# A change to a kernel

A Trainium2 kernel in Tile. Each change is traced through the code before it is run; then its result is given, and at the end why.

## The inputs

From the reference program:

~~~python
D_MODEL = 1024
BATCH = 1
SEQ = 1024
DEPTH = 1
DEC_BATCH = 8
DEC_SEQ = 4
PAST_LEN = 8192
PAGE_SIZE = 128
GM_WIDTH = D_MODEL
GM_GROUPS = 8
GM_GROUP_DIM = GM_WIDTH // GM_GROUPS
GM_CHUNK = 128
DN_HEADS = 8
DN_HEAD_DIM = D_MODEL // DN_HEADS
DN_WIDTH = DN_HEADS * DN_HEAD_DIM
DN_CONV = 4
DN_CHUNK = 64
D_FF = 2816
IN_COLS = 2 * GM_WIDTH + 4 * DN_WIDTH + 2 * DN_HEADS + 2 * D_MODEL
ALPHA = (2.0 * DEPTH) ** 0.25
BETA_INIT = (8.0 * DEPTH) ** -0.25
LN_EPS = 1e-5
RMS_EPS = 1e-6
kernel_name = 'hybrid_gmlp_gdn_macaron_deepnorm_step'
_first_inputs = setup_inputs
_narrow_inputs = setup_inputs
~~~

The reference program's inputs, by name, type and shape:

~~~text
x_prompt: float32 [1, 1024, 1024]
x_sample: float32 [8, 4, 1024]
state_conv: float32 [1, 8, 3, 3072]
state_ssm: float32 [1, 8, 8, 128, 128]
ffn1_w_up: float32 [1, 1024, 5632]
ffn1_w_down: float32 [1, 2816, 1024]
ln1_g: float32 [1, 1024]
ln1_b: float32 [1, 1024]
w_in: float32 [1, 1024, 8208]
b_in: float32 [1, 8208]
gm_v_g: float32 [1, 1024]
gm_v_b: float32 [1, 1024]
gm_w_s: float32 [1, 8, 128, 128]
gm_b_s: float32 [1, 8, 128]
dn_conv_w: float32 [1, 4, 3072]
dn_a_log: float32 [1, 8]
dn_dt_bias: float32 [1, 8]
dn_norm_w: float32 [1, 128]
w_branch_a: float32 [1, 1024, 1024]
w_branch_b: float32 [1, 1024, 1024]
w_out: float32 [1, 1024, 1024]
ln2_g: float32 [1, 1024]
ln2_b: float32 [1, 1024]
ffn2_w_up: float32 [1, 1024, 5632]
ffn2_w_down: float32 [1, 2816, 1024]
ln3_g: float32 [1, 1024]
ln3_b: float32 [1, 1024]
~~~

## The kernel

This version passes the check below. Parts that the changes do not touch are left out, as marked.

~~~python
import math
from collections import deque
from contextlib import ExitStack
import numpy as np
import concourse.bacc as bacc
import concourse.bass as bass
import concourse.tile as tile
from concourse import mybir
from concourse.bass_utils import run_bass_kernel_spmd
F32 = mybir.dt.float32
F32R = mybir.dt.float32r
I32 = mybir.dt.int32
# ... lines 13 to 17 left out
P = 128
NT = 1056
NP = 1024
NV = NP + 56
C = 352
NC = 3
ORD = (2, 0, 1)
LONE, PAIR = 2, (0, 1)
PRODS = (1, 5, 6, 2, 7, 3, 4)
KT = 8
NFF = 22
NH = 8
NCH = 8
ALPHA = 2.0 ** 0.25
# ... lines 32 to 39 stand in the diff
PLN = 0
PB = 48
PCW = PB + 64
PNW = PCW + 96
# ... lines 44 to 46 left out
def host_consts():
# ... lines 48 to 53 left out
    c[:, CM1:CM1 + P] = np.where(j < p, 0.0, -1e30)
    c[:, CM2:CM2 + P] = np.where(p <= j, 0.0, 1e30)
# ... lines 56 to 62 left out
    c[:32, CBM:CBM + 8] = s // 4 == np.arange(8)[None, :]
# ... lines 64 to 69 left out
def pack(inp):
    a = {n: np.asarray(v) for n, v in inp.items()}
    x = np.concatenate([a["x_prompt"].reshape(NP, 1024), a["x_sample"].reshape(32, 1024)], 0)
# ... lines 73 to 79 left out
    o = {"u": 0, "gv": 1024, "q": 2048, "k": 3072, "v": 4096, "z": 5120, "bd": 6144, "ga": 6160, "gb": 7184}
    order = ["k", "q", "v", "u", "ga", "gb", "z", "gv"]
# ... lines 82 to 88 left out
    prm = [fm(a[f"ln{i}_{s}"][0]) for i in (1, 2, 3) for s in "gb"]
# ... lines 90 to 101 left out
    d["cst"] = host_consts()
# ... lines 103 to 106 left out
def unpack(r):
# ... lines 108 to 111 left out
    cs = cv[:, :, 3:].reshape(24, P, 8, 3).transpose(2, 3, 0, 1).reshape(1, 8, 3, 3072)
# ... lines 113 to 115 left out
    return (c(y[:NP]).reshape(1, NP, 1024), c(y[NP:]).reshape(8, 4, 1024), c(cp), c(sp), c(cs), c(ss),
# ... lines 117 to 143 left out
class Act:
# ... lines 145 to 154 left out
    def hi(self, k, c, n=1):
        return self.tile("h", c)[:, k * C:(k + n) * C]
    def lo(self, k, c, n=1):
        return self.tile("l", c)[:, k * C:(k + n) * C]
class Stream:
    def __init__(self, k, specs):
        self.k, self.specs = k, specs
        self.raw, self.parts = {}, {}
        self.nd = self.ns = 0
    def load_to(self, n):
        while self.nd < min(n, len(self.specs)):
# ... lines 166 to 168 left out
            self.raw[self.nd] = t
            self.nd += 1
    def split_to(self, n, slack=2.0):
        k, nc = self.k, self.k.nc
        while self.ns < min(n, len(self.specs)):
            i = self.ns
            self.load_to(i + 1)
            k.cur = k.pet
            _, w, sc = self.specs[i]
            raw = self.raw.pop(i)
            if w == 128:
                self.ns += 1
                hl = k.row("wbd", F32R, 256).rearrange("p (k x) -> p k x", x=32)
                r3 = raw.rearrange("p (k x) -> p k x", x=16)
                nc.scalar.copy(hl[:, :, 0:16], r3)
                nc.vector.tensor_tensor(out=hl[:, :, 16:32], in0=r3, in1=hl[:, :, 0:16].bitcast(F32), op=ALU.subtract)
                self.parts[i] = hl
                continue
            hi = k.row(f"wh{i}", F32R, w)
# ... lines 188 to 194 stand in the diff
            self.parts[i] = (hi, lo)
            self.ns += 1
    def take(self, i):
        self.load_to(i + 1)
        return self.raw.pop(i)
    def first(self):
        hi, lo = self.k.row("wh0", F32R, 1024), self.k.row("wl0", F32R, 1024)
        self.parts[0] = (hi, lo)
        self.ns = 1
        return self.raw.pop(0), hi, lo
    def get(self, i):
        self.split_to(i + 1)
        return self.parts[i]
class Kern:
    def __init__(self, nc, tc, I, O, scratch=None):
        self.cur = 0.0
        self.nc, self.tc, self.I, self.O = Core(self, nc), tc, I, O
        self.dbg = scratch or {}
        self.pend = []
        self.lanes = {}
        self.pet = 0.0
# ... lines 216 to 222 stand in the diff
        return self.rows.tile([P, w], dt, name=f"{name}_{self.n}", tag="row")
    def small(self, name, w=C, dt=F32):
        self.n += 1
        return self.smalls.tile([P, w], dt, name=f"{name}_{self.n}", tag="sm")
    def tiny(self, name, w):
        self.n += 1
        return self.tinies.tile([P, w], F32, name=f"{name}_{self.n}", tag="ty")
# ... lines 230 to 241 left out
    def tt(self, out, in0, in1, op, slack=0.4):
        v, g = self.nc.vector, self.nc.gpsimd
        n = 1
        for d in out.shape[1:]:
            n *= d
        tv, tg = max(v.end, self.cur) + 0.1 + n * 1.04e-3, max(g.end, self.cur) + 0.12 + n * 2.2e-3
        (g if tg < tv + slack else v).tensor_tensor(out=out, in0=in0, in1=in1, op=op)
# ... lines 249 to 284 left out
    def drain(self, g):
        while True:
# ... lines 287 to 291 left out
    def drain_all(self):
        while self.lanes:
# ... lines 294 to 327 left out
    def unit_piece(self, ui, X, c, evac, fresh=False):
        hi, lo = self.st.get(ui)
        ps = self.ps()
        def mm():
            self.mm3(ps, lambda k: (hi[:, k * P:(k + 1) * P], lo[:, k * P:(k + 1) * P]),
                     lambda k: (X.hi(k, c), X.lo(k, c)), range(KT), fresh=fresh)
        self.piece(mm, lambda: evac(ps))
    def bd_piece(self, ui, X, c, evac):
        nc = self.nc
        w = self.st.get(ui)
        ps = self.ps()
        def mm():
            for k in range(KT):
                nc.tensor.matmul(ps[0:32, :C], w[:, k], X.hi(k, c), start=(k == 0), stop=False)
                nc.tensor.matmul(ps[0:16, :C], w[:, k, 0:16], X.lo(k, c), start=False, stop=(k == KT - 1))
# ... lines 343 to 355 left out
    def accv(self, f, c):
        return self.acc[f // 4][:, (f % 4) * NT + c * C:(f % 4) * NT + (c + 1) * C]
    def acc4(self, h, c):
        return self.acc[h].rearrange("p (k n) -> p k n", k=4)[:, :, c * C:(c + 1) * C]
    def sum_step(self, f, c):
        if f % 2 == 0 or f == 1:
            return
        if c == LONE and self.aside:
# ... lines 364 to 374 left out
    def ln_gen(self, c, which, emit):
        nc = self.nc
        v = nc.vector
        slack = SOON if which == 2 and c in PAIR else PAIRED if which == 0 and c in PAIR else ELSE
# ... lines 379 to 387 left out
        yield (self.sumend[c] + slack[0],)
# ... lines 389 to 393 left out
        mub = mu[:, :C].unsqueeze(1).to_broadcast([P, 2, C])
# ... lines 395 to 409 left out
        yield (self.cur + slack[1],)
# ... lines 411 to 415 left out
        y = self.tiny("vy", 3)
# ... lines 417 to 419 left out
        yield slack[2] + (0.0 if which == 2 and c in PAIR else 1.2)
        rs = self.ps("rs")
        for i, (o, n) in enumerate(((0, 128), (128, 128), (256, 96))):
            nc.tensor.matmul(rs[:, o:o + n], y[:, i:i + 1].to_broadcast([P, P]), self.ident[:, 128 - n:128], start=True, stop=True)
# ... lines 424 to 426 left out
        def scale(fs):
# ... lines 428 to 433 left out
        if not calm:
            scale(range(8))
# ... lines 436 to 448 left out
    def split_to(self, t):
        hi, lo, x = t
        self.nc.scalar.copy(hi, x)
        self.tt(lo, x, hi.bitcast(F32), ALU.subtract)
# ... lines 453 to 469 left out
    def ffn(self, base, X, c, wait, last, side, tail):
# ... lines 471 to 479 left out
        st = self.st
# ... lines 481 to 532 left out
        self.nc.scalar.activation(hh, u, AF.Copy, scale=0.25)
# ... lines 534 to 564 left out
    def sums_gen(self, T, ready, whole):
        nc = self.nc
        H4 = 4 * C
        v3 = lambda x: x.rearrange("p (k n) -> p k n", k=4)
        B = [[self.acc4(h, c) for c in PAIR] for h in range(2)]
# ... lines 570 to 576 left out
        def split(p, i, x):
            hi, lo = (v3(y)[:, i:i + 2] for y in T[p])
# ... lines 579 to 636 left out
    def prep(self, at, W, e):
        nc, st = self.nc, self.st
# ... lines 639 to 647 left out
        if kind == "down":
            def wd(j):
                raw = st.take(at["d", j])
                hi, lo = self.row(f"wh{j}", F32R, 1024), self.row(f"wl{j}", F32R, 1024)
# ... lines 652 to 656 left out
        A, S = {}, {}
        s_sum, s_lo = (0.7, 1.5) if e > 1 else (-1.0, -1.0)
        def load():
            for h, k in enumerate("ag"):
                raw = st.take(at[k, j])
# ... lines 662 to 666 left out
        def plain(p, h, k):
            hi, lo = room(p)
            nc.scalar.copy(hi, A[h, k])
            self.tt(lo, A[h, k], hi.bitcast(F32), ALU.subtract, s_lo)
        def halves(p, x):
            hi, lo = room(p)
            nc.scalar.copy(hi, x)
            self.tt(lo, x, hi.bitcast(F32), ALU.subtract, s_lo)
        def s0():
            load()
            r = self.row("st", F32, 1024)
            S[1], S[2] = r[:, 0:512], r[:, 512:1024]
            self.tt(S[1], A[1, 0], A[1, 1], ALU.add, s_sum)
            self.tt(S[2], S[1], A[0, 0], ALU.subtract, s_sum)
            self.tt(A[1, 0], A[0, 0], A[1, 0], ALU.subtract, s_sum)
# ... lines 682 to 686 left out
        def s3():
            plain(2, 0, 1)
            self.tt(A[0, 1], A[0, 1], S[2], ALU.subtract, s_sum)
        def s4():
            halves(7, A[1, 0])
        def s5():
            halves(3, A[0, 1])
# ... lines 694 to 696 left out
    def ffn_pair(self, at, W, T, need, last, tail, side):
        nc, st = self.nc, self.st
# ... lines 699 to 704 left out
        def up(j, done):
            H[j] = self.row(f"h{j}", F32R), self.ext[:, (8 + j % 4) * C:(9 + j % 4) * C]
            bank = {n: self.ps(n) for n in "AFB"}
            A, F, B = (bank[n][:, :C] for n in "AFB")
            p1, u2, f5 = (self.small(n) for n in ("p1", "u2", "f5"))
            t0, t1 = self.small("t0"), self.small("t1")
            def silu():
                (hh0, hl0), (hh1, hl1) = hidden(j, 0), hidden(j, 1)
                nc.scalar.activation(t1, u2, AF.Tanh, scale=0.5)
                v.tensor_tensor(out=t0, in0=t0, in1=A, op=ALU.mult)
                nc.scalar.activation(hh0, t0, AF.Copy, scale=0.25)
                v.scalar_tensor_tensor(out=t1, in0=t1, scalar=1.0, in1=u2, op0=ALU.add, op1=ALU.mult)
                v.tensor_tensor(out=t1, in0=t1, in1=f5, op=ALU.mult)
                v.scalar_tensor_tensor(out=hl0, in0=t0, scalar=0.25, in1=hh0.bitcast(F32), op0=ALU.mult, op1=ALU.subtract)
                self.quarter(hh1, hl1, t1)
            def e2():
                v.tensor_tensor(out=p1, in0=p1, in1=B, op=ALU.add)
            def e7():
                v.tensor_tensor(out=f5, in0=f5, in1=A, op=ALU.add)
                nc.scalar.activation(t0, p1, AF.Tanh, scale=0.5)
# ... lines 725 to 727 left out
            part = {1: (A, True, lambda: nc.scalar.copy(p1, A)), 5: (F, True, lambda: nc.scalar.copy(f5, F)),
                    6: (A, False, lambda: nc.scalar.copy(u2, A)), 2: (B, True, e2), 7: (A, False, e7), 3: (F, False, e3),
                    4: (A, False, silu)}
# ... lines 731 to 739 left out
        for e, (kind, js) in enumerate(ev):
# ... lines 741 to 746 left out
            if e + 2 < len(ev):
                k2, j2 = ev[e + 2]
                st.load_to(at["d" if k2 == "down" else "g", j2[-1]] + 1)
            def done():
                hold[0] += 1
                while nxt and (k - len(nxt) + 1) * n <= hold[0] * (k + 1):
                    nxt.popleft()()
            if kind == "up":
                up(js[0], done)
                if js[0] == NFF - 1:
                    self.flush()
                    st.ns = at["d", NFF - 1] + 1
# ... lines 759 to 771 left out
    def mix_specs(self):
        I = self.I
# ... lines 774 to 776 left out
        for kind, u0, js in (("k", 0, range(8)), ("q", 8, range(8)), ("v", 16, range(8)), ("z", 48, range(8)),
                             ("ga", 32, range(GA)), ("gv", 56, range(8)), ("ga", 32, range(GA, 8)), ("gb", 40, range(GB)), ("u", 24, range(8)),
                             ("gb", 40, range(GB, 8))):
# ... lines 780 to 790 left out
    def block(self, keys, X, evac, major=False, wait=None, done=None, start=None):
        st, at = self.st, self.at
        if major:
            st.split_to(at[keys[0]] + 2)
            for c in ORD:
                if wait:
                    wait(c)
                for i, key in enumerate(keys):
                    if c == ORD[0]:
                        st.split_to(at[key] + 2)
                        st.load_to(at[key] + 4)
                        if start:
                            start(key)
                    ev = lambda ps, key=key, c=c: evac(key, c, ps)
                    if key[0] == "bd":
                        self.bd_piece(at[key], X, c, ev)
                    else:
                        self.unit_piece(at[key], X, c, ev, fresh=(i == 0 and wait is not None))
                if done:
                    self.pend.append(lambda c=c: done(c))
        else:
            for key in keys:
                st.split_to(at[key] + 1)
                st.load_to(at[key] + 3)
                if start:
                    start(key)
                for c in ORD:
                    self.unit_piece(at[key], X, c, lambda ps, key=key, c=c: evac(key, c, ps))
                    if c == ORD[0]:
                        st.split_to(at[key] + 2)
                        st.load_to(at[key] + 4)
    def bias(self, u):
        return self.prm[:, PB + u:PB + u + 1]
    def bd_gen(self, bdf):
        nc, con = self.nc, self.const
# ... lines 826 to 838 left out
        def t3(name):
            return self.tiny(name, 72).rearrange("p (n x) -> p n x", x=8)
        t = t3("bt")
        nc.scalar.activation(t, b3[:, :, 0:8], AF.Tanh, scale=0.5)
        v.tensor_scalar(out=self.beta, in0=t, scalar1=0.5, scalar2=0.5, op0=ALU.mult, op1=ALU.add)
        xx = t3("xx")
        v.tensor_tensor(out=xx, in0=b3[:, :, 8:16], in1=self.rdt[:, 8:16].unsqueeze(1).to_broadcast([P, 9, 8]), op=ALU.add)
# ... lines 846 to 848 left out
        nc.scalar.activation(ex, ab, AF.Exp, scale=-1.0)
# ... lines 850 to 865 left out
        ea = self.tiny("ea", 8)
        nc.scalar.activation(ea, self.rdt[:, 0:8], AF.Exp)
        g = t3("g")
        v.scalar_tensor_tensor(out=g, in0=p, scalar=-1.0, in1=ea.unsqueeze(1).to_broadcast([P, 9, 8]), op0=ALU.mult, op1=ALU.mult)
        gs = self.tiny("gs", 64).rearrange("p (b h) -> p b h", b=8)
        v.tensor_tensor(out=gs[0:32], in0=g[0:32, 8:9, :].to_broadcast([32, 8, 8]),
                        in1=self.cst[0:32, CBM:CBM + 8].unsqueeze(2).to_broadcast([32, 8, 8]), op=ALU.mult)
        yield
        pg = self.ps("pg")
        gp = g[:, 0:8, :].rearrange("p n h -> p h n")
        gc = self.tiny("gc", 64)
        v.tensor_copy(gc.rearrange("p (h n) -> p h n", h=8), gp)
        mm = nc.tensor.matmul
        mm(pg[:, 0:64], self.umat, gc, start=True, stop=True)
        mm(pg[:, 64:128], self.ones, gc, start=True, stop=True)
        mm(pg[0:64, 128:136], self.cst[0:32, CU4:CU4 + 64], g[0:32, 8, :], start=True, stop=True)
        mm(pg[0:32, 136:144], self.cst[0:32, CO4:CO4 + 32], g[0:32, 8, :], start=True, stop=True)
# ... lines 883 to 888 stand in the diff
        v.tensor_tensor(out=dl, in0=tot, in1=self.Gt, op=ALU.subtract)
        nc.scalar.activation(self.eGl, dl, AF.Exp)
        nc.scalar.activation(self.eTot, tot, AF.Exp)
        v.tensor_copy(self.Gs, pg[0:64, 128:136])
        ds_ = self.tiny("ds", 8)
        v.tensor_tensor(out=ds_[0:32], in0=pg[0:32, 136:144], in1=self.Gs[0:32], op=ALU.subtract)
        nc.scalar.activation(self.eGls[0:32], ds_[0:32], AF.Exp)
        nc.scalar.activation(self.eGs, self.Gs, AF.Exp)
        nc.scalar.activation(self.eTots, pg[:, 144:208], AF.Exp)
        yield
        pt = self.ps("gt")
        nc.tensor.transpose(pt[0:64, 0:P], self.Gt, self.ident)
# ... lines 901 to 908 left out
    def conv_start(self, un):
        i = self.extfree.pop(0) if self.extfree else None
        pc = self.row(f"pc{un}", F32, NV) if i is None else self.ext[:, i * NV:(i + 1) * NV]
        return pc, i
    def smp(self, x):
        return x[:, NP:NV].rearrange("p (b t) -> p b t", t=7)
    def conv_evac(self, pc, un, c, ps):
        a, b = self.nc.scalar.activation, self.bias(un)
        pc = pc[0]
        sx = self.smp(pc)
        if c < 2:
            a(pc[:, c * C:(c + 1) * C], ps[:, 0:C], AF.Identity, bias=b)
        else:
# ... lines 922 to 928 stand in the diff
        nc.scalar.activation(acc, pc, AF.Identity, scale=w[3])
        yield
        nc.sync.dma_start(self.O["cv"][un, :, 0:3], pc[:, NP - 3:NP])
        nc.sync.dma_start(self.O["cv"][un, :, 3:27].rearrange("p (b i) -> p b i", i=3), self.smp(pc)[:, :, 4:7])
        for i in (2, 1, 0):
            a = acc[:, 3 - i:NV]
            nc.vector.scalar_tensor_tensor(out=a, in0=pc[:, 0:NV - 3 + i], scalar=w[i], in1=a, op0=ALU.mult, op1=ALU.add)
            if i == 0 and ext is not None:
                self.extfree.append(ext)
            yield
# ... lines 939 to 947 stand in the diff
        for n in range(8):
            nc.tensor.transpose((pa, pb)[n // 4][:, (n % 4) * P:(n % 4 + 1) * P], src[:, n * P:(n + 1) * P], self.ident)
        self.pe(8, 0.107)
        return pa, pb
# ... lines 952 to 961 left out
    def v3(self, x):
        return x.rearrange("p (n j) -> p n j", j=P)
    def bc(self, col, n0=0, n=8):
        return col[:, n0:n0 + n].unsqueeze(2).to_broadcast([P, n, P])
# ... lines 966 to 969 left out
    def k_gen(self, h, pc):
        nc = self.nc
        v = nc.vector
        while not self.gdone:
            yield 1.0
# ... lines 975 to 994 stand in the diff
            v.tensor_tensor(out=self.v3(self.halves(kt)[i]), in0=self.v3(x), in1=self.bc(eg, 4 * i, 4), op=ALU.mult)
        self.sumsq(pa, pb, self.ssk, h)
        yield
        pa, pb = self.mm8(acc, acc)
        sp, rk = self.tiny("sp", 8), self.tiny("rk", 8)
        v.tensor_scalar(out=sp, in0=self.ssk[:, h, 0:8], scalar1=4e-6, scalar2=None, op0=ALU.add)
        v.reciprocal(rk, sp)
        v.tensor_tensor(out=self.brk[:, h, 0:8], in0=self.beta[:, 0:8, h], in1=rk, op=ALU.mult)
        nc.sync.dma_start(self.sckt[:, :, h, :].rearrange("n p j -> p n j"), self.v3(kt))
        yield
# ... lines 1005 to 1013 stand in the diff
            i = slice(s * 64, (s + 1) * 64)
            nc.sync.dma_start(self.scNd[h, s].rearrange("n i j -> i n j"), n3[i, :, i])
# ... lines 1016 to 1046 stand in the diff
        self.qdone += 1
    def rsi_gen(self):
        v = self.nc.vector
        while self.kdone < 8:
            yield 1.0
        x, y, t = self.tiny("rx", 72), self.tiny("ry", 72), self.tiny("rt", 72)
# ... lines 1053 to 1068 stand in the diff
            nc.vector.tensor_tensor(out=self.v3(self.halves(vt)[i]), in0=self.v3(x), in1=self.bc(self.rsi[:, h, :], 4 * i, 4), op=ALU.mult)
# ... lines 1070 to 1075 stand in the diff
        while self.kdone < 8:
            yield 1.0
        yield 4.0
        Ab, Tb = self.big("sA", 4096), self.big("sT", 4096)
# ... lines 1080 to 1082 left out
        A, T = Ab.rearrange("p (i j) -> p i j", j=64), Tb.rearrange("p (i j) -> p i j", j=64)
        yield 8.0
        m = self.row("sP", F32, 1024)
        for j in range(63):
# ... lines 1087 to 1089 left out
            v.tensor_tensor(out=x, in0=T[:, j, 0:n].unsqueeze(1).to_broadcast([P, w, n]), in1=A[:, j + 1:64, j:j + 1].to_broadcast([P, w, n]),
                            op=ALU.mult)
            v.tensor_tensor(out=t, in0=t, in1=x, op=ALU.add)
            while v.end > self.pet + (0.8 if self.vdone == 8 else -1.5):
                yield -1.0
        for s in range(4):
            nc.scalar.copy(A[:, s * 16:(s + 1) * 16, :], T[:, :, s * 16:(s + 1) * 16].rearrange("p i j -> p j i"))
# ... lines 1097 to 1100 left out
    def comb_gen(self, h):
        nc = self.nc
        while not self.solved:
            yield 1.0
        tt = self.row(f"tt{h}", F32, 1024)
        t3 = self.v3(tt)
# ... lines 1107 to 1122 left out
        nc.scalar.copy(xx[0:64], px[0:64])
# ... lines 1124 to 1130 left out
        nc.scalar.copy(t3[0:64, :, 64:128], px[0:64].rearrange("p (n j) -> p n j", j=64))
        yield
        nc.vector.tensor_tensor(out=t3, in0=t3, in1=self.bc(self.brk[:, h, :]), op=ALU.mult)
# ... lines 1134 to 1151 left out
    def scan_gen(self, g):
# ... lines 1153 to 1155 left out
        S = None
        while self.combed < 8:
            yield 1.0
        yield 5.0 * g
        for c in range(8):
            while c not in self.sct:
                yield 0.5
            vt, tt, kp, kt = self.sct[c]
            if c:
                x = self.mm4(kp, S, g)
# ... lines 1166 to 1169 left out
            x = self.mm4(tt, vt, g)
            yield
            while self.omm < c:
# ... lines 1173 to 1178 left out
            eT = self.eTot.rearrange("p (h n) -> p h n", h=8)[:, 4 * g:4 * g + 4, c]
            if c:
                t = self.cur
                nc.gpsimd.tensor_tensor(out=self.v3(S2[:, sl]), in0=self.v3(S[:, sl]), in1=self.bc(eT, 0, 4), op=ALU.mult)
                self.cur = t
            nc.scalar.copy(W[:, sl], x)
# ... lines 1185 to 1196 left out
            S = S2
            yield
        nc.sync.dma_start(self.O["sp"].rearrange("p h j -> p (h j)")[:, sl], S[:, sl])
    def o_gen(self, c, qp, qk, S, W):
# ... lines 1201 to 1214 left out
        nc.sync.dma_start(self.v3(z), self.scz[:, :, c * P:(c + 1) * P].rearrange("h p t -> p h t"))
        on = self.row("on", F32, 1024)
        yield from self.o_norm(po, slice(0, P), on, self.ssq[:, :, c])
# ... lines 1218 to 1227 left out
        nc.sync.dma_start(self.scyb[:, :, c * P:(c + 1) * P].rearrange("h p t -> p h t"), self.v3(z))
        self.odone += 1
    def o_norm(self, src, rows, on, eq):
# ... lines 1231 to 1233 left out
        ms, x, y, t = (self.tiny(n, nh)[rows] for n in ("ms", "ox", "oy", "ot"))
# ... lines 1235 to 1240 left out
        for i, p in enumerate(src):
            v.tensor_tensor(out=self.v3(on)[rows, 4 * i:4 * i + 4], in0=self.v3(p)[rows],
                            in1=y[:, 4 * i:4 * i + 4].unsqueeze(2).to_broadcast([rows.stop - rows.start, 4, P]), op=ALU.mult)
    def sample_gen(self, i):
# ... lines 1245 to 1249 left out
        while self.vdone < 8:
            yield 1.0
        ks = self.row("ks", F32, 416)
        nc.sync.dma_start(ks[:, 0:384], self.scks[:, hs, :].rearrange("p h x -> p (h x)"))
# ... lines 1254 to 1275 left out
        pt, pv, pk = self.ps("st"), self.ps("st"), self.ps("skk")
# ... lines 1277 to 1283 left out
        sq, x, y, t = (self.tiny(n, 4) for n in ("sq", "sx", "sy", "st"))
# ... lines 1285 to 1287 left out
        nc.scalar.copy(kt[kqr], pt[kqr])
        nc.scalar.copy(vt[kqr], pv[kqr])
        def mask(o):
            return self.cst[0:32, o:o + 32].unsqueeze(1).to_broadcast(m4)
        v.tensor_tensor(out=d3[0], in0=self.Gs[kr, hs].unsqueeze(2).to_broadcast(m4), in1=d3[3], op=ALU.subtract)
        v.tensor_tensor(out=d3[1], in0=d3[0], in1=mask(CM1S), op=ALU.add)
        v.tensor_tensor(out=d3[2], in0=d3[0], in1=mask(CM2S), op=ALU.add)
        nc.scalar.activation(d3[1], d3[1], AF.Exp)
        nc.scalar.activation(d3[2], d3[2], AF.Exp, scale=-1.0)
# ... lines 1297 to 1299 left out
        br = self.brk[kr, hs, 8]
        v.tensor_tensor(out=br, in0=self.beta[kr, 8, hs], in1=t[kr], op=ALU.mult)
        brs = br.unsqueeze(2).to_broadcast(m4)
        p3 = pk[kr, 0:256].rearrange("p (h g j) -> p h g j", g=2, j=32)
        N = d3[1]
        v.scalar_tensor_tensor(out=N, in0=p3[:, :, 0], scalar=-1.0, in1=N, op0=ALU.mult, op1=ALU.mult)
# ... lines 1306 to 1312 stand in the diff
        self.pe(4, 0.1)
        self.rsqrt(y[kr], x[kr], t[kr])
        v.scalar_tensor_tensor(out=x[kr], in0=x[kr], scalar=0.5, in1=y[kr], op0=ALU.mult, op1=ALU.mult)
        self.tt(self.v3(vt)[kr], self.v3(vt)[kr], x[kr].unsqueeze(2).to_broadcast(b4), ALU.mult)
        eqs = self.tiny("seq", 4)
        v.tensor_scalar(out=eqs[qr], in0=sq[qr], scalar1=4e-6, scalar2=1.28e-4, op0=ALU.add, op1=ALU.mult)
        self.tt(self.v3(kt)[kr], self.v3(kt)[kr], self.eGls[kr, hs].unsqueeze(2).to_broadcast(b4), ALU.mult)
# ... lines 1320 to 1327 left out
        idb = ident[0:32, 0:32].unsqueeze(1).to_broadcast(m4)
        nc.scalar.copy(d3[3], p3)
# ... lines 1330 to 1347 left out
        v.tensor_tensor(out=self.v3(kS)[kqr], in0=self.v3(p)[kqr], in1=self.eGs[:, hs].unsqueeze(2).to_broadcast([64, 4, P]), op=ALU.mult)
        self.tt(vt[kr], vt[kr], kS[kr], ALU.subtract)
# ... lines 1350 to 1356 left out
        self.pe(4, 0.218)
        yield
        W = kS[kqr]
        km = {}
# ... lines 1361 to 1367 stand in the diff
        yield
        po = self.ps("so")
        for h in range(4):
            mm(po[kqr, h * P:(h + 1) * P], qk[:, h, :], W[:, h * P:(h + 1) * P], start=True, stop=True)
# ... lines 1372 to 1374 left out
        v.tensor_tensor(out=on[qr], in0=po[qr], in1=kS[qr], op=ALU.add)
        yield
        yield from self.o_norm((on,), qr, on, eqs[qr])
        while self.zdone < 3 * (4 * i + 4):
# ... lines 1379 to 1385 stand in the diff
        self.pe(4, 0.1)
        yield 2.0
        v.scalar_tensor_tensor(out=zs, in0=pt[:, 0:128], scalar=self.nwh, in1=zs, op0=ALU.mult, op1=ALU.mult)
        yield
        nc.sync.dma_start(self.scyb[hs, :, 1024:1056].rearrange("h p t -> p h t"), zs.rearrange("p (h t) -> p h t", t=32))
        eT = self.eTots.rearrange("p (b h) -> p b h", b=8)
# ... lines 1392 to 1408 left out
    def biased(self, ps, b):
        x, s = self.small("gx"), self.small("gq")
        self.nc.scalar.activation(x, ps[:, 0:C], AF.Identity, bias=b)
        self.nc.scalar.activation(s, x, AF.Square, scale=math.sqrt(0.044715))
        return x, s
    def gelu2(self, x, s, out=None):
# ... lines 1415 to 1417 left out
        nc.scalar.activation(s, s, AF.Tanh, scale=GC)
        yield
        nc.vector.scalar_tensor_tensor(out=s if out is None else out, in0=s, scalar=1.0, in1=x, op0=ALU.add, op1=ALU.mult)
    def gv_gen(self, j, gts, vtm):
        nc = self.nc
        while gts.get(("n", j), 0) < 3:
# ... lines 1424 to 1429 left out
        for n in range(8):
            nc.scalar.copy(vtm[n][:, j * P:(j + 1) * P], (pa, pb)[n // 4][:, (n % 4) * P:(n % 4 + 1) * P])
        nc.scalar.copy(vtm[8][0:32, j * P:(j + 1) * P], ps[0:32, 0:P])
    def gvln_gen(self, vtm, hold):
# ... lines 1434 to 1439 left out
        while "vtm" not in hold:
            yield 1.0
        mv = self.tiny("mv", 18)
        m3 = mv.rearrange("p (n x) -> p n x", x=2)
        v.memset(mv, 1.0)
        for n in range(9):
            m = P if n < 8 else 32
            st = self.tiny("bst", 12)
            for i in range(2):
                v.bn_stats(out=st[0:m, i * 6:(i + 1) * 6], in_=vtm[n][0:m, i * 512:(i + 1) * 512])
            v.bn_aggr(out=m3[0:m, n, :], in_=st[0:m].rearrange("p (a b) -> p a b", a=2))
            yield -0.5
        vx, vy, vt = self.tiny("vx", 9), self.tiny("vy", 9), self.tiny("vt", 9)
        v.tensor_scalar(out=vx, in0=m3[:, :, 1], scalar1=4e-5, scalar2=None, op0=ALU.add)
        self.rsqrt(vy, vx, vt)
        for n in range(9):
            m = P if n < 8 else 32
            x = vtm[n][0:m]
            v.tensor_scalar(out=x, in0=x, scalar1=m3[0:m, n, 0:1], scalar2=vy[0:m, n:n + 1], op0=ALU.subtract, op1=ALU.mult)
            self.tt(x, x, gr[0:m], ALU.mult)
            self.tt(x, x, br[0:m], ALU.add, 1.0)
# ... lines 1461 to 1472 left out
        nc.gpsimd.affine_select(out=self.v3(ws), in_=self.v3(ws), pattern=[[0, 8], [1, P]], base=0, channel_multiplier=-1,
# ... lines 1474 to 1477 left out
    def mix_gen(self, g, vtm, hold, out):
        nc = self.nc
        pa, pb, pc = self.ps("xa"), self.ps("xb"), self.ps("xc")
# ... lines 1481 to 1483 left out
        nc.tensor.matmul(pc[:, 0:32], vtm[8][0:32, sl], hold["wss"][0:32, g, :], start=True, stop=True)
# ... lines 1485 to 1487 left out
        for i, x in enumerate((pa, pb)):
            nc.vector.tensor_tensor(out=self.v3(out[:, i * 512:(i + 1) * 512]), in0=self.v3(x),
                                    in1=bs.unsqueeze(1).to_broadcast([P, 4, P]), op=ALU.add)
        nc.vector.tensor_tensor(out=out[:, 1024:1056].rearrange("p (b t) -> p b t", t=4), in0=pc[:, 0:32].rearrange("p (b t) -> p b t", t=4),
                                in1=bs[:, 0:4].unsqueeze(1).to_broadcast([P, 8, 4]), op=ALU.add)
        hold["mixed"] = g + 1
    def mixer(self, base, X, wait, last, x1s):
        nc = self.nc
        I, con = self.I, self.const
        v = nc.vector
        self.at = {s[3]: i for i, s in enumerate(self.specs) if i >= base}
# ... lines 1499 to 1505 stand in the diff
        nc.sync.dma_start(self.rdt, I["rows"][0, RAL:RAL + 16].partition_broadcast(P))
        v.memset(bbd, 0.0)
        nc.sync.dma_start(bbd[0:16], I["bbd"])
        hbias = con("hb", [P, 24])
        v.tensor_scalar(out=hbias, in0=self.prm[:, PB + UGA:PB + UGA + 24], scalar1=0.5, scalar2=None, op0=ALU.mult)
        nwh = self.nwh = con("nwh", [P, 1])
# ... lines 1512 to 1515 left out
        self.scG, self.scGs = sc("G", (64, P)), sc("Gs", (8, 32))
        for n in ("kp", "kt", "qp", "qk", "vt", "tt"):
# ... lines 1518 to 1522 left out
        self.scks = sc("ks", (P, 8, 96))
        self.scz, self.scyb = sc("z", (8, P, NT)), sc("yb", (8, P, NT))
        scg = {n: sc(n, (8, P, NT)) for n in ("ga", "gb")}
        scya = sc("ya", (NC, P, KT, C))
        self.ext, self.extfree = self.exts.tile([P, 4 * NV], F32, name="extm", tag="ext"), [0, 1, 2, 3]
        self.stc = con("stc", [P, 24 * 24])
# ... lines 1529 to 1536 left out
        def evac(key, c, ps):
            kind, h = key
            if kind == "bd":
                nc.scalar.activation(bdf[0:32, c * C:(c + 1) * C], ps[0:32, 0:C], AF.Identity, bias=bbd)
# ... lines 1541 to 1543 left out
            un = {"k": 0, "q": 8, "v": 16}[kind] + h
            self.conv_evac(pcs[key], un, c, ps)
            if c == ORD[-1]:
                pc = pcs.pop(key)
# ... lines 1548 to 1553 stand in the diff
        self.block(kqv[4:], X, evac, start=start)
        def z_gen(j, c, z, t):
            v.scalar_tensor_tensor(out=z, in0=t, scalar=1.0, in1=z, op0=ALU.add, op1=ALU.mult)
            yield
            nc.sync.dma_start(self.scz[j, :, c * C:(c + 1) * C], z)
            self.zdone += 1
        def evac_z(key, c, ps):
            j = key[1]
            z, t = self.small("z"), self.small("tz")
            nc.scalar.activation(z, ps[:, 0:C], AF.Identity, bias=self.bias(UZ + j))
            nc.scalar.activation(t, ps[:, 0:C], AF.Tanh, scale=0.5, bias=hbias[:, 16 + j:17 + j])
# ... lines 1565 to 1569 left out
        def evac_g(key, c, ps):
# ... lines 1571 to 1573 left out
            nc.scalar.activation(t, ps[:, 0:C], AF.Tanh, scale=0.5, bias=hbias[:, i:i + 1])
            self.add_bg(g_gen(scg[kind][j, :, c * C:(c + 1) * C], t), None, 0.8)
        sg = [self.add_bg(self.sample_gen(i), "samp") for i in range(2)]
        self.block([("z", j) for j in range(8)], X, evac_z)
        self.block([("ga", j) for j in range(GA)], X, evac_g)
# ... lines 1579 to 1581 left out
        def gt_gen(j, c, x, t):
            yield from self.gelu2(x, t, gts[j][:, c * C:(c + 1) * C])
            gts["n", j] = gts.get(("n", j), 0) + 1
        def evac_gv(key, c, ps):
# ... lines 1586 to 1588 left out
            self.add_bg(gt_gen(j, c, *self.biased(ps, self.bias(56 + j))), None, 1.0)
# ... lines 1590 to 1593 left out
        self.block([("gv", j) for j in range(8)], X, evac_gv)
# ... lines 1595 to 1601 left out
        self.block([("ga", j) for j in range(GA, 8)] + [("gb", j) for j in range(GB)], X, evac_g)
# ... lines 1603 to 1606 left out
        def u_gen(j, c, x, u):
            yield from self.gelu2(x, u)
            while hold["mixed"] <= j:
# ... lines 1610 to 1613 left out
        def evac_u(key, c, ps):
            self.add_bg(u_gen(key[1], c, *self.biased(ps, self.bias(UU + key[1]))), None, 1.0)
# ... lines 1616 to 1625 left out
        self.block([("u", j) for j in range(8)], X, evac_u, start=start_u)
# ... lines 1627 to 1630 left out
        def load_split(Y, src, c):
            for k in range(0, KT, 3):
                n = min(3, KT - k)
                x = self.row("yr")[:, 0:n * C]
                nc.sync.dma_start(x.rearrange("p (k n) -> p k n", k=n), src(c, k, n))
                yield 3.5
                self.split_to((Y.hi(k, c, n), Y.lo(k, c, n), x))
                yield -1.0
# ... lines 1639 to 1645 stand in the diff
        tg = {}
        scpa = sc("pa", (8, P, NT))
        def mv(f, c):
            return M[f // 4][:, (f % 4) * NT + c * C:(f % 4) * NT + (c + 1) * C]
        def start_p(key):
            kind, j = key
            if kind == "pb":
                tg[key] = [self.row(f"{n}{j}") for n in ("ga", "gb", "pa")]
                for x, n in zip(tg[key], (scg["ga"], scg["gb"], scpa)):
                    nc.sync.dma_start(x, n[j])
                self.later(4.0, lambda: gate(key))
        def gate(key):
            if len(tg[key]) == 3:
                ga, pa = tg[key][0], tg[key].pop()
                self.tt(ga, ga, pa, ALU.mult, 4.0)
        def evac_p(key, c, ps):
            kind, j = key
            sl = slice(c * C, (c + 1) * C)
            if kind == "pa":
                t = self.small("pa")
                nc.scalar.copy(t, ps[:, 0:C])
# ... lines 1667 to 1669 left out
            ga, gb = tg[key]
            v.tensor_tensor(out=gb[:, sl], in0=ps[:, 0:C], in1=gb[:, sl], op=ALU.mult)
            self.tt(mv(j, c), gb[:, sl], ga[:, sl], ALU.add, 1.0)
# ... lines 1673 to 1682 left out
        self.block(pa[:3], YA, evac_p, major=True, wait=wait_of("a"), start=start_p)
        self.block(pa[3:5], YA, evac_p, start=start_p)
        self.flush()
        self.drain_all()
        self.block(pa[5:], YA, evac_p, major=True, done=done_a, start=start_p)
# ... lines 1688 to 1690 left out
        def m_gen(c):
# ... lines 1692 to 1698 left out
            for f in range(8):
                nc.scalar.activation(mv(f, c), mv(f, c), AF.Identity, scale=ALPHA, bias=self.ab[:, f:f + 1])
        def done_b(c):
            gens["m", c] = self.add_bg(m_gen(c), None, 1.0)
        self.block(pb[:3], YB, evac_p, major=True, wait=wait_of("b"), start=start_p)
        self.block(pb[3:5], YB, evac_p, start=start_p)
        self.block(pb[5:], YB, evac_p, major=True, done=done_b, start=start_p)
        YB.drop()
        self.acc = M
        for i, cs in enumerate(((LONE,), PAIR)):
            self.flush()
            for c in cs:
                self.drain(gens["m", c])
            for f in range(8):
                ui = self.at["o", i * 8 + f]
                self.st.split_to(ui + (3 if i == 0 else 2))
                self.st.load_to(ui + 5)
                for c in cs:
# ... lines 1717 to 1721 left out
            for c in cs:
                self.pend.append(lambda c=c: last(c))
        return self.at["o", 15] + 1
    def build(self, ctx, upto="all"):
# ... lines 1726 to 1746 left out
        self.st = Stream(self, [s[:3] for s in self.specs])
        if self.dbg.get("free"):
            print("free", tile.free_sbuf_bytes_per_partition(tc))
        self.acc = [self.big("acc0"), self.big("acc1")]
        X = Act(self, "x")
# ... lines 1752 to 1754 left out
        self.st.load_to(1)
        load_x(2)
        self.st.load_to(6)
        cst = self.const("cst", [P, CW])
        nc.sync.dma_start(cst, I["cst"])
        self.prm = self.const("prm", [P, PW])
        nc.sync.dma_start(self.prm, I["prm"])
        self.ident, self.ones, self.umat = cst[:, CI:CI + P], cst[:, CO:CO + P], cst[:, CU:CU + P]
        self.cst = cst
        self.ab = self.const("ab", [P, 8])
        def wait_x(c):
            w, hi, lo = self.st.first()
            for g in range(4):
                if g < 2:
                    sl = slice(g * 512, (g + 1) * 512)
                    nc.scalar.copy(hi[:, sl], w[:, sl])
                    nc.vector.tensor_tensor(out=lo[:, sl], in0=w[:, sl], in1=hi[:, sl].bitcast(F32), op=ALU.subtract)
                xl, xh = (t.rearrange("p (k n) -> p k n", k=2) for t in (X.lo(2 * g, c, 2), X.hi(2 * g, c, 2)))
                x = self.acc4(g // 2, c)[:, g % 2 * 2:g % 2 * 2 + 2]
                nc.scalar.copy(xh, x)
                nc.vector.tensor_tensor(out=xl, in0=x, in1=xh.bitcast(F32), op=ALU.subtract)
# ... lines 1776 to 1787 left out
        def norm_x(X, s, f, c, z, b):
            if s == 0:
                nc.scalar.activation(X.hi(f, c), z, AF.Identity, bias=b)
            else:
                nc.vector.scalar_tensor_tensor(out=X.lo(f, c), in0=z, scalar=b, in1=X.hi(f, c).bitcast(F32), op0=ALU.add, op1=ALU.subtract)
# ... lines 1793 to 1810 left out
        def emit2(s, f, c, z, b):
            if c == LONE:
                norm_x(X2, s, f, c, z, b)
                if s:
                    nc.scalar.activation(z, z, AF.Identity, bias=b)
            elif s == 0:
                nc.scalar.activation(z, z, AF.Identity, bias=b)
                whole[0] += 1 / 16
        def emit3(s, f, c, z, b):
# ... lines 1820 to 1824 left out
            else:
                nc.scalar.activation(y, z, AF.Identity, bias=b)
            nc.sync.dma_start(O["y"][f, :, c * C:(c + 1) * C], y)
        def half(base, X, wait, last, load, tail, side):
# ... lines 1829 to 1837 left out
            self.aside = True
            self.ffn(base, X, LONE, wait, last, mid, first)
            self.flush()
            self.aside = False
            def need(p, through=False):
                if p not in ready or through:
                    self.flush()
                while p not in ready or through:
# ... lines 1846 to 1856 left out
                nc.gpsimd.tensor_scalar(out=self.ab, in0=self.prm[:, PLN + 8:PLN + 16], scalar1=ALPHA, scalar2=None, op0=ALU.mult)
                whole[0] += 1
        def tail1(n):
            def g(i):
# ... lines 1861 to 1867 stand in the diff
            gens["lone"] = self.add_bg(lone_gen())
        n = half(0, X, wait_x, laster(0, emit1), load1, tail1, side1)
        self.flush()
        if upto == "ffn1":
# ... lines 1872 to 1883 left out
        def side2():
            self.ended = True
# ... lines 1886 to 1888 left out
def make(nc, ins, outs, upto="all", scratch=None):
    I = {n: nc.dram_tensor("in_" + n, a.shape, mybir.dt.from_np(a.dtype), kind="ExternalInput").ap() for n, a in ins.items()}
# ... lines 1891 to 1899 left out
~~~

## The check

Each version is built for the chip and then run in the instruction-level simulator with its race detector on. The run must end, and the outputs must be finite and agree with the reference within bounds. A version can fail by a data race, a semaphore race, a deadlock, NaN or inf, wrong values, a read of memory that it has not written, or a refusal by the build. The simulator fills memory that was never written with NaN and refuses most reads of bytes that still belong to an earlier tile. Tile gives a tile its slot at its first write; tiles of one tag take their slots in the order in which the code first writes them, while other ready work may be reordered; a deadlock over slots is found when the kernel is built.

## Change 1, to the kernel above

~~~diff
--- before.py
+++ after.py
@@ -32,8 +32,9 @@
 NROWS = 19
 NSMALL = 8
 SOON, PAIRED, ELSE = (0.7, 0.7, 0.7), (2.0, 1.5, 1.5), (4.0, 3.0, 2.5)
+NOPOOL = -99.0
 GC = math.sqrt(2.0 / math.pi)
-GA, GB = 6, 3
+GA, GB = 8, 5
 CI, CU, CO, CM1, CM2, CU4, CO4, CM1S, CM2S, CBM = 0, 128, 256, 384, 512, 640, 704, 736, 768, 800
 CW = 808
 UK, UQ, UV, UU, UGA, UGB, UZ = 0, 8, 16, 24, 32, 40, 48
@@ -188,7 +189,7 @@
             lo = k.row(f"wl{i}", F32R, w)
             if sc == 1.0:
                 nc.scalar.copy(hi, raw)
-                k.tt(lo, raw, hi.bitcast(F32), ALU.subtract, slack)
+                k.tt(lo, raw, hi.bitcast(F32), ALU.subtract, NOPOOL if k.convs else slack)
             else:
                 nc.scalar.activation(hi, raw, AF.Copy, scale=sc)
                 nc.vector.scalar_tensor_tensor(out=lo, in0=raw, scalar=sc, in1=hi.bitcast(F32), op0=ALU.mult, op1=ALU.subtract)
@@ -216,7 +217,7 @@
         self.ssum, self.sumend = {}, {}
         self.gdone, self.solved, self.combed, self.kdone, self.qdone = False, False, 0, 0, 0
         self.sct, self.scw, self.scn, self.vdone, self.zdone, self.odone, self.omm = {}, {}, {}, 0, 0, 0, 0
-        self.ended, self.aside = False, False
+        self.ended, self.aside, self.convs, self.rdone = False, False, False, False
         self.n = 0
     def row(self, name, dt=F32, w=NT):
         self.n += 1
@@ -883,6 +884,7 @@
         mm(pg[:, 144:208], self.ones[0:32, :], gs[0:32].rearrange("p b h -> p (b h)"), start=True, stop=True)
         yield
         v.tensor_copy(self.Gt, pg[:, 0:64])
+        v.tensor_scalar(out=self.nGt, in0=pg[:, 0:64], scalar1=-1.0, scalar2=None, op0=ALU.mult)
         tot = self.tiny("tot", 64)
         v.tensor_copy(tot, pg[:, 64:128])
         dl = self.tiny("dl", 64)
@@ -922,7 +924,7 @@
             a(pc[:, 2 * C:NP], ps[:, 0:320], AF.Identity, bias=b)
             self.nc.scalar.copy(sx[:, :, 0:3], self.stc[:, un * 24:(un + 1) * 24].rearrange("p (b i) -> p b i", i=3))
             a(sx[:, :, 3:7], ps[:, 320:352].rearrange("p (b t) -> p b t", t=4), AF.Identity, bias=b)
-    def conv(self, pc, un, acc, cs):
+    def conv(self, pc, un, acc):
         nc = self.nc
         pc, ext = pc
         w = [self.prm[:, PCW + un * 4 + i:PCW + un * 4 + i + 1] for i in range(4)]
@@ -939,9 +941,11 @@
         th = self.row("th", F32, NV)
         nc.scalar.activation(th, acc, AF.Tanh, scale=0.5)
         yield
-        nc.vector.scalar_tensor_tensor(out=acc[:, 0:NP], in0=th[:, 0:NP], scalar=1.0, in1=acc[:, 0:NP], op0=ALU.add, op1=ALU.mult)
-        nc.vector.scalar_tensor_tensor(out=cs.rearrange("p (b t) -> p b t", t=4), in0=self.smp(th)[:, :, 3:7], scalar=1.0,
-                                       in1=self.smp(acc)[:, :, 3:7], op0=ALU.add, op1=ALU.mult)
+        nc.vector.scalar_tensor_tensor(out=acc, in0=th, scalar=1.0, in1=acc, op0=ALU.add, op1=ALU.mult)
+    def conv_smp(self, acc, h, i):
+        cs = self.tiny("cs", 32)
+        self.nc.scalar.copy(cs.rearrange("p (b t) -> p b t", t=4), self.smp(acc)[:, :, 3:7])
+        self.nc.sync.dma_start(self.scks[:, h, i * 32:(i + 1) * 32], cs)
     def tr8(self, src):
         nc = self.nc
         pa, pb = self.ps("ta"), self.ps("tb")
@@ -975,20 +979,16 @@
         hb = self.big(f"hb{h}", 4096)
         A = [hb[:, i * 1024:(i + 1) * 1024] for i in range(4)]
         nc.sync.dma_start(A[0], self.scG[h * 8:(h + 1) * 8, :].rearrange("n j -> (n j)").partition_broadcast(P))
-        acc = A[1]
-        full, cs = self.row(f"k{h}", F32, NV), self.tiny("cs", 32)
-        yield from self.conv(pc, h, full, cs)
-        Gh = self.Gt[:, h * 8:(h + 1) * 8]
-        self.tt(self.v3(A[2]), self.bc(Gh), self.v3(A[0]), ALU.subtract, 2.0)
-        nc.sync.dma_start(self.scks[:, h, 0:32], cs)
-        nc.scalar.activation(A[0], A[0], AF.Exp)
-        yield 2.0
-        acc = full
+        acc = self.row(f"k{h}", F32, NV)
+        yield from self.conv(pc, h, acc)
+        self.tt(self.v3(A[2]), self.v3(A[0]), self.cst[:, CM1:CM1 + P].unsqueeze(1).to_broadcast([P, 8, P]), ALU.subtract, NOPOOL)
+        yield 3.5
         nc.sync.dma_start(self.sckr[h], acc[:, 0:1024])
         pa, pb = self.tr8(acc)
-        self.tt(self.v3(A[2]), self.v3(A[2]), self.cst[:, CM1:CM1 + P].unsqueeze(1).to_broadcast([P, 8, P]), ALU.add, 2.0)
-        yield
-        nc.scalar.activation(A[2], A[2], AF.Exp)
+        self.conv_smp(acc, h, 0)
+        nc.scalar.activation(A[0], A[0], AF.Exp)
+        yield
+        self.decay(A[2], self.Gt, h, -1.0)
         eg = self.eGl[:, h * 8:(h + 1) * 8]
         kt = A[1]
         for i, x in enumerate((pa, pb)):
@@ -1005,9 +1005,9 @@
         for i, x in enumerate((pa, pb)):
             y = self.halves(A[2])[i]
             v.scalar_tensor_tensor(out=y, in0=x, scalar=-1.0, in1=y, op0=ALU.mult, op1=ALU.mult)
-        self.tt(self.v3(A[2]), self.v3(A[2]), self.bc(self.brk[:, h, :]), ALU.mult, 2.0)
+        self.tt(self.v3(A[2]), self.v3(A[2]), self.bc(self.brk[:, h, :]), ALU.mult, NOPOOL)
         kp = A[3]
-        self.tt(kp, acc[:, 0:1024], A[0], ALU.mult, 2.0)
+        self.tt(kp, acc[:, 0:1024], A[0], ALU.mult, NOPOOL)
         yield
         n3 = self.v3(A[2])
         for s in range(2):
@@ -1016,31 +1016,34 @@
         nc.sync.dma_start(self.scN[h], n3[64:128, :, 0:64])
         nc.sync.dma_start(self.sckp[:, :, h, :].rearrange("n p j -> p n j"), self.v3(kp))
         self.kdone += 1
+    def decay(self, x, G, h, scale):
+        for n in range(8):
+            y = x[:, n * P:(n + 1) * P]
+            self.nc.scalar.activation(y, y, AF.Exp, scale=scale, bias=G[:, h * 8 + n:h * 8 + n + 1])
     def q_gen(self, h, pc):
         nc = self.nc
         v = nc.vector
-        acc, cs = self.row(f"q{h}", F32, NV), self.tiny("cs", 32)
+        acc = self.row(f"q{h}", F32, NV)
         k, gb = self.row("kr", F32, 1024), self.row("gb", F32, 1024)
         nc.sync.dma_start(k, self.sckr[h])
         nc.sync.dma_start(gb, self.scG[h * 8:(h + 1) * 8, :].rearrange("n j -> (n j)").partition_broadcast(P))
-        yield from self.conv(pc, 8 + h, acc, cs)
+        yield from self.conv(pc, 8 + h, acc)
         e2 = self.row("e2", F32, 1024)
-        nc.sync.dma_start(self.scks[:, h, 32:64], cs)
-        yield 2.0
+        yield 3.5
         pa, pb = self.tr8(acc)
+        self.conv_smp(acc, h, 1)
+        self.tt(self.v3(e2), self.v3(gb), self.cst[:, CM2:CM2 + P].unsqueeze(1).to_broadcast([P, 8, P]), ALU.subtract, NOPOOL)
         yield
         self.sumsq(pa, pb, self.ssq, h)
-        self.tt(self.v3(e2), self.v3(gb), self.bc(self.Gt[:, h * 8:(h + 1) * 8]), ALU.subtract, 2.0)
         nc.scalar.activation(gb, gb, AF.Exp)
-        self.tt(self.v3(e2), self.v3(e2), self.cst[:, CM2:CM2 + P].unsqueeze(1).to_broadcast([P, 8, P]), ALU.subtract, 2.0)
         yield
         pa, pb = self.mm8(k, acc)
-        nc.scalar.activation(e2, e2, AF.Exp)
+        self.decay(e2, self.nGt, h, 1.0)
         yield
         for i, x in enumerate((pa, pb)):
             y = self.halves(e2)[i]
             v.tensor_tensor(out=y, in0=x, in1=y, op=ALU.mult)
-        self.tt(acc[:, 0:1024], acc[:, 0:1024], gb, ALU.mult, 2.0)
+        self.tt(acc[:, 0:1024], acc[:, 0:1024], gb, ALU.mult, NOPOOL)
         yield
         nc.sync.dma_start(self.scqp[:, :, h, :].rearrange("n p j -> p n j"), self.v3(acc[:, 0:1024]))
         nc.sync.dma_start(self.scqk[:, :, h, :].rearrange("n p j -> p n j"), self.v3(e2))
@@ -1053,16 +1056,19 @@
         v.tensor_scalar(out=x, in0=self.ssk.rearrange("p h n -> p (h n)"), scalar1=4e-6, scalar2=None, op0=ALU.add)
         self.rsqrt(y, x, t)
         v.scalar_tensor_tensor(out=self.rsi.rearrange("p h n -> p (h n)"), in0=x, scalar=0.5, in1=y, op0=ALU.mult, op1=ALU.mult)
+        self.rdone = True
         while self.qdone < 8:
             yield 1.0
         v.tensor_scalar(out=self.ssq, in0=self.ssq, scalar1=4e-6, scalar2=1.28e-4, op0=ALU.add, op1=ALU.mult)
     def v_gen(self, h, pc):
         nc = self.nc
-        acc, cs = self.row(f"v{h}", F32, NV), self.tiny("cs", 32)
-        yield from self.conv(pc, 16 + h, acc, cs)
-        yield 2.5
+        acc = self.row(f"v{h}", F32, NV)
+        yield from self.conv(pc, 16 + h, acc)
+        yield 3.5
+        while not self.rdone:
+            yield 0.5
         pa, pb = self.tr8(acc)
-        nc.sync.dma_start(self.scks[:, h, 64:96], cs)
+        self.conv_smp(acc, h, 2)
         yield
         vt = self.row("vt", F32, 1024)
         for i, x in enumerate((pa, pb)):
@@ -1070,6 +1076,7 @@
         yield
         nc.sync.dma_start(self.scvt[:, :, h, :].rearrange("n p j -> p n j"), self.v3(vt))
         self.vdone += 1
+        self.convs = self.vdone < 8
     def solve_gen(self):
         nc = self.nc
         v = nc.vector
@@ -1306,7 +1313,7 @@
         v.tensor_tensor(out=N, in0=N, in1=brs, op=ALU.mult)
         qk = D[kqr, 768:1024].rearrange("p (h j) -> p h j", j=64)
         v.tensor_tensor(out=qk[kr, :, 32:64], in0=p3[:, :, 1], in1=d3[2], op=ALU.mult)
-        yield
+        yield 3.0
         pt = self.ps("snt")
         for h in range(4):
             tr(pt[kr, h * 32:(h + 1) * 32], N[:, h, :], ident[0:32, 0:32])
@@ -1361,7 +1368,7 @@
         def spread(h):
             km[h] = self.row("km", F32, 1024)
             self.tt(self.v3(km[h])[kqr], kt[kqr, h * P:(h + 1) * P].unsqueeze(1).to_broadcast([64, 8, P]),
-                    self.cst[0:64, CBM:CBM + 8].unsqueeze(2).to_broadcast([64, 8, P]), ALU.mult, 2.0)
+                    self.cst[0:64, CBM:CBM + 8].unsqueeze(2).to_broadcast([64, 8, P]), ALU.mult, NOPOOL)
         nc.scalar.copy(kS[kr], pw[kr])
         spread(0)
         spread(1)
@@ -1379,7 +1386,7 @@
             yield 1.0
         zs = self.small("zs", P)
         nc.sync.dma_start(zs.rearrange("p (h t) -> p h t", t=32), self.scz[hs, :, 1024:1056].rearrange("h p t -> p h t"))
-        yield
+        yield 5.0
         pt = self.ps("spt")
         for h in range(4):
             tr(pt[:, h * 32:(h + 1) * 32], on[qr, h * P:(h + 1) * P], ident[qr, 32:64])
@@ -1499,7 +1506,7 @@
         d3 = lambda n, a, b, p=P: con(n, [p, a, b])
         self.beta = d3("beta", 9, 8)
         self.ssk, self.ssq, self.brk, self.rsi = (d3(n, 8, 9) for n in ("ssk", "ssq", "brk", "rsi"))
-        self.Gt, self.eGl, self.eTot, self.eTots = (con(n, [P, 64]) for n in ("Gt", "eGl", "eTot", "eTots"))
+        self.Gt, self.nGt, self.eGl, self.eTot, self.eTots = (con(n, [P, 64]) for n in ("Gt", "nGt", "eGl", "eTot", "eTots"))
         self.Gs, self.eGls, self.eGs = (con(n, [64, 8]) for n in ("Gs", "eGls", "eGs"))
         self.rdt = con("rdt", [P, 16])
         bbd = con("bbd", [32, 1])
@@ -1548,6 +1555,7 @@
                 f = {"k": self.k_gen, "q": self.q_gen, "v": self.v_gen}[kind]
                 gens[key] = self.add_bg(f(h, pc), f"{kind}{h % 2}", 0.8)
         kqv = [(n, h) for n in "kqv" for h in range(8)]
+        self.convs = True
         self.block(kqv[:2] + [("bd", 0)] + kqv[2:4], X, evac, major=True, wait=wait, start=start)
         gens["rsi"] = self.add_bg(self.rsi_gen())
         gens["solve"] = self.add_bg(self.solve_gen(), "delta")
@@ -1639,7 +1647,6 @@
         YB, YA = Act(self, "yb"), Act(self, "ya")
         def done_g(c):
             gens["a", c] = self.add_bg(load_split(YA, lambda c, k, n: scya[c, :, k:k + n, :], c))
-        self.block([("gb", j) for j in range(GB, 5)], X, evac_g)
         self.block([("gb", j) for j in range(5, 8)], X, evac_g, major=True, done=done_g)
         X.drop()
         M = []
@@ -1861,7 +1868,7 @@
                 def f():
                     self.st.load_to(n + 4)
                     if i > 2:
-                        self.st.split_to(n + i - 2)
+                        self.st.split_to(n + i - 2, NOPOOL)
                 return f
             return [g(i) for i in range(6)]
         def side1():
~~~

### Trace

1. Hunks in order.
- Constants: `NOPOOL = -99.0`; `GA, GB` go from 6, 3 to 8, 5.
- `split_to`: slack for `tt` becomes NOPOOL while `k.convs`.
- New flags `convs`, `rdone`.
- `bd_gen`: new write `nGt = -pg[:, 0:64]` on VectorE.
- `conv`: `cs` argument dropped; one `scalar_tensor_tensor` over all NV columns; new `conv_smp` (tiny tag "ty", 32 wide, ScalarE copy, DMA to `scks`).
- `k_gen`: `A[2] = A[0] - CM1`, then `decay(A[2], Gt, h, -1.0)`; `exp(A[0])` moved.
- `k_gen` tail: engine choice only.
- New `decay`; `q_gen`: `e2 = gb - CM2`, `decay(e2, nGt, h, 1.0)`.
- `rsi_gen` sets `rdone`; `v_gen` waits for it.
- `v_gen` clears `convs`; yields in `sample_gen` lengthened; `spread` on NOPOOL.
- `nGt` declared [P, 64]; `convs = True`; block `gb` in `range(GB, 5)` removed; `tail1` passes NOPOOL.

2. NOPOOL. `tt` picks `g if tg < tv + slack else v`. With slack -99, VectorE is taken unless its estimate lags by 99. Both engines were already reachable from these calls. Operands `A[0]`, `A[2]`, `cst`, `gb`, `acc` are all SBUF starting at partition 0. `spread` reads `kt[kqr]` and `cst[0:64]`; both cover 64 partitions from 0 (`copy(kt[kqr], ...)`, broadcast `[64, 8, P]`), so the two inputs share a start quadrant. `lo` as float32r output on VectorE is also written by `nc.vector.tensor_tensor(out=lo[:, sl], ...)` in `wait_x`.

3. k arithmetic. Let Gp = `Gt[p, 8h+n]`, Gj = broadcast row `A[0]`. Old: exp(Gp - Gj + CM1). New: x = Gj - CM1, then exp(-1·x + Gp) = exp(Gp - Gj + CM1). The Trainium skill, ScalarE: Activation LUTs, gives `func(scale*in + bias)` with a [128,1] pointer bias allowed. Masked entry: CM1 = -1e30, x = 1e30, argument -1e30, exp 0. Unmasked (j < p): CM1 = 0, Gp - Gj ≤ 0 for a cumulative sum of negative g. No inf, since the mask sits inside the argument. Bias columns: h=0 gives 0..7, h=3 gives 24..31, h=7 gives 56..63, within 64. `x[:, n*P:(n+1)*P]` at n=7 ends at 1024, the width of `A[2]`.
Is `A[0]` exponentiated before the subtraction? Code order: `tt(A[2], A[0], CM1)` first, `activation(A[0], A[0], Exp)` after the yield; Tile records that write-after-read. `kp = acc * A[0]` comes later and sees exp(Gj), as before.

4. q arithmetic. Old: exp((Gj - Gp) - CM2). New: e2 = Gj - CM2, then exp(e2 + nGt) with nGt = -Gp. Same value; masked gives exp(-1e30) = 0. `tt(e2, gb, CM2)` is written before `activation(gb, gb, Exp)`, so it reads raw G.

5. Who writes `nGt` before the first read? `bd_gen`, one line after `tensor_copy(self.Gt, pg[:, 0:64])`, from the same PSUM columns, one PSUM input, all 128 partitions × 64. Its neighbours on VectorE read `pg` too, so no second engine is added to that bank at that point. `q_gen` has no `gdone` wait, but it opens with a DMA from `scG` and from `sckr[h]`; `sckr[h]` is written by `k_gen`, which starts only after `while not self.gdone`. Any q trace that reads a written `sckr` is therefore traced after `nGt`. Its 256 bytes per partition are small growth.

6. The moved `sckr[h]` write. Old `k_gen`: conv, `yield 2.0`, write `sckr[h]`. New: conv, `yield 3.5`, write. Can `q_gen(h)` trace its read `dma_start(k, self.sckr[h])` before that? For h=7: k7 is added at its last evac; q7 comes eight units later, each three pieces of 24 matmuls at N=352, roughly 10 µs a unit. Lane `k1` holds k1, k3, k5, k7; in the major block k0..k3 finish together, leaving a backlog of two per lane, and each k generator grows by 1.5. q0 needs only k0, the head of its lane. q7 needs k7 past its conv, with about 80 µs of margin against a backlog of a few generators. The lane scheduler is left out, so this count is approximate; the margin exceeds the 4 × 1.5 added per lane many times.

7. Full-width activation. `acc`, `th` are both `row(..., F32, NV)`, NV = 1080. `activation(acc, pc, Identity, scale=w[3])` writes all 1080 columns and `th` is written from all of `acc`. `pc` is covered: 0:352, 352:704, 704:1024, and `sx` 8×7 = 56 columns through `0:3` and `3:7`. No unwritten byte. Columns `0:3` of each sample group now get silu too, but only `smp(acc)[:, :, 3:7]` is read by `conv_smp`, which holds (th+1)·acc, the same as old `cs`. Offsets i·32 for i = 0, 1, 2 give 0:32, 32:64, 64:96, matching the removed DMAs.

8. `conv_smp` order against the reader. `sample_gen` waits `vdone < 8` then reads `scks`. In `v_gen`, `conv_smp(acc, h, 2)` precedes `vdone += 1`. v now needs `rdone`, which needs `kdone == 8`, after each k `conv_smp`. For q, `conv_smp` precedes the in-place `acc *= gb` in code order, and that multiply touches only 0:1024. q7's `conv_smp` comes right after its conv, eight units before v7 completes. In `v_gen`, `cs` lives shorter than before, easing tag "ty".

9. `rdone`. `rsi_gen` is added after the first block and sets `rdone` after writing `rsi`; `v_gen` reads `rsi[:, h, :]` after its wait, which strengthens the order. It depends on k generators only, which do not wait on v, so no cycle at trace time. The wait sits before `tr8`, so no PSUM bank is held while waiting.

10. GA, GB. `mix_specs` order becomes ga 0..7, gv, (empty), gb 0..4, u, gb 5..7. Consumers: `range(GA)` = ga 0..7; `range(GA, 8)` empty plus `range(GB)` = gb 0..4, so that block is non-empty; u; the removed block `range(GB, 5)` would be empty; then gb 5..7. Order matches, all 8 ga and 8 gb units are produced. The removed block had no `wait` or `done`. The u block now starts two units later in PE time relative to gv, helping `hold["mixed"]`.

11. Row slots, 19 of tag "row". `k_gen`, `q_gen` and `v_gen` allocate the same rows. `e2` is now first written after `tr8`, one yield earlier than before; `conv` yields are 1.5 longer. In `sample_gen` longer yields hold rows and a small longer, during z and ga blocks, where GA = 8 gives two more units before gv allocates. The peak cannot be formed: pool sizes for `big`, `ps` and the lane logic are left out. A slot deadlock is possible but no printed line shows one.

12. Weighing. The arithmetic is equal in steps 3, 4 and 7; no certain fault was found. Possible ones, in order: a slot deadlock from retiming (step 11), a `sckr` read traced before its delayed write (step 6). The riskiest new access is the `nGt` bias read in `decay(e2, self.nGt, h, 1.0)`, closed by `v.tensor_scalar(out=self.nGt, in0=pg[:, 0:64], scalar1=-1.0, ...)` in `bd_gen`. The version is expected to pass.

Verdict before the run: it passes the check (chance of passing: 77 in 100).

### Result

The version passed the check.

## Why change 1 passed

A near version read memory that it had not written, or went out of bounds:

~~~text
RuntimeError: Attempt to read data for sbuf tensor rsi_7230 (id: 733) accessed memory that's uninitialized
~~~

From that version to this one:

~~~diff
--- before.py
+++ after.py
@@ -218,5 +218,5 @@
         self.gdone, self.solved, self.combed, self.kdone, self.qdone = False, False, 0, 0, 0
         self.sct, self.scw, self.scn, self.vdone, self.zdone, self.odone, self.omm = {}, {}, {}, 0, 0, 0, 0
-        self.ended, self.aside, self.convs = False, False, False
+        self.ended, self.aside, self.convs, self.rdone = False, False, False, False
         self.n = 0
     def row(self, name, dt=F32, w=NT):
@@ -1057,4 +1057,5 @@
         self.rsqrt(y, x, t)
         v.scalar_tensor_tensor(out=self.rsi.rearrange("p h n -> p (h n)"), in0=x, scalar=0.5, in1=y, op0=ALU.mult, op1=ALU.mult)
+        self.rdone = True
         while self.qdone < 8:
             yield 1.0
@@ -1065,4 +1066,6 @@
         yield from self.conv(pc, 16 + h, acc)
         yield 3.5
+        while not self.rdone:
+            yield 0.5
         pa, pb = self.tr8(acc)
         self.conv_smp(acc, h, 2)
~~~

The fragile place is the read `self.bc(self.rsi[:, h, :], 4 * i, 4)` in `v_gen`. The only printed writer of `rsi` is the `scalar_tensor_tensor(out=self.rsi.rearrange(...))` in `rsi_gen`, which is traced after `while self.kdone < 8`.

The rule comes from the code and the message, not from a skill page. The generators are interleaved while the kernel is traced, and a read traced before its write has no writer to wait for.

The near version lacks `self.rdone = True` and `while not self.rdone: yield 0.5`. It stopped on `rsi_7230` as uninitialized. The message names the tensor but not the instruction; the reader is likely the multiply of an early `v_gen`. With the flag, that read is traced after all 8 × 9 = 72 columns are written.

The same read stands in the kernel before the change with no printed wait, so trace timing likely protected it. A likely trigger is the pause before `tr8`: it grew by 1.5 in `k_gen` (2.0 to 3.5, four generators per lane) but by 1.0 in `v_gen` (2.5 to 3.5). This attribution is not run, and the lane scheduler is left out.

The wait makes no cycle, since the printed lines of `k_gen` do not wait on v. The pass is a simulator result; the chip is not run.

The trace in hindsight. Step 9 decided it, though it called the `rdone` wait one that "strengthens the order"; the near version shows it is needed. Step 12 named `nGt` as riskiest and passed over `rsi`.

False steps:
- Step 10, "u block now starts two units later ... relative to gv": five units lie between both before (ga 6, 7, gb 0..2) and after (gb 0..4).
- Step 11, "`conv` yields are 1.5 longer": `v_gen` grew by 1.0.

Steps 2 (`kqr`), 6 (unit time, lanes), 8 (q7 before v7) and 11 (pools) rested on left-out lines or estimates. The pass settles, for this build, the slot deadlock and the early `sckr` read: neither occurred.

To carry over. When a change alters the yields or engine choices of interleaved generators in a Tile kernel, list each tensor that one generator writes and another reads. Check that a flag set after the write, and not timing alone, holds the reader back.
